# A change to a kernel

A Trainium2 kernel in raw Bass. Each change is traced through the code before it is run; then its result is given, and at the end why.

## The inputs

From the reference program:

~~~python
D_MODEL = 1024
BATCH = 1
SEQ = 256
DEPTH = 2
N_A_LAYERS = DEPTH // 2
N_B_LAYERS = DEPTH - N_A_LAYERS
QB = 128
DA_HEAD_DIM = 64
DA_HEADS = D_MODEL // (2 * DA_HEAD_DIM)
DA_QK = DA_HEADS * 2 * DA_HEAD_DIM
DA_V = DA_HEADS * 2 * DA_HEAD_DIM
DA_IN = 2 * DA_QK + DA_V + DA_V
LAMBDA_INIT = tuple(0.8 - 0.6 * math.exp(-0.3 * l) for l in range(N_A_LAYERS))
SB_HEAD_DIM = 64
SB_HEADS = D_MODEL // SB_HEAD_DIM
SB_W = SB_HEADS * SB_HEAD_DIM
SB_IN = SB_W + SB_W
ROPE_THETA = 500000.0
ROT_DIM = DA_HEAD_DIM // 4
RMS_EPS = 1e-6
N_AB_LAYERS = (DEPTH + 1) // 2
N_C_LAYERS = DEPTH // 2
M_HEADS = 4
M_QK_DIM = 64
M_V_DIM = 128
M_CHUNK = 64
GATE_SOFTCAP = 15.0
G_HEADS = 4
G_K_DIM = 128
G_V_DIM = 128
G_CHUNK = 64
SHORT_CONV = 4
C_HEADS = 8
C_K_DIM = D_MODEL // C_HEADS
C_V_DIM = D_MODEL // C_HEADS
C_CHUNK = 32
D_FF = 2816
FFN_CONV = 3
EPS = 1e-6
M_QK = M_HEADS * M_QK_DIM
M_V = M_HEADS * M_V_DIM
G_QK = G_HEADS * G_K_DIM
G_V = G_HEADS * G_V_DIM
def setup_inputs(seed=0):
    out = dict(first_inputs(seed))
    for name, value in second_inputs(seed + 1).items():
        if name != "x":
            out[name + "_2"] = value
    return out
def setup_inputs(seed=0):
    import zlib
    import numpy as np
    out = dict(_drawn_inputs(seed))
    spreads = {}
    factors = {'a_q_norm': 3.567,
     'a_k_norm': 3.083,
     'a_lk2': 8.0,
     'a_subln': 2.781,
     'kv_norm': 4.094,
     'b_norm': 3.904,
     'norm_gains_2': 3.275,
     'ab_m_norm_2': 8.0,
     'ab_g_a_log_2': 8.0,
     'ab_g_dt_bias_2': 3.098,
     'ab_g_norm_2': 8.0,
     'c_lb_logits_2': 8.0,
     'c_norm_2': 8.0,
     'ffn_conv_b_2': 8.0}
    for name, (base, spread) in spreads.items():
        noise = np.random.default_rng([zlib.crc32(name.encode()), seed]).standard_normal(out[name].shape)
        drawn = base * np.exp(spread * noise) if base else spread * noise
        out[name] = __import__('jax').numpy.asarray(drawn.astype(out[name].dtype))
    for name, factor in factors.items():
        out[name] = (out[name] * factor).astype(out[name].dtype)
    return out
~~~

## The kernel

This version passes the check below. Parts that the changes do not touch are left out, as marked.

~~~python
import itertools
import math
import numpy as np
import concourse.bass as bass
from concourse import mybir
F32 = mybir.dt.float32
F32R = mybir.dt.float32r
I32 = mybir.dt.int32
ALU = mybir.AluOpType
ACT = mybir.ActivationFunctionType
AX = mybir.AxisListType
P = 128
D = 1024
S = 256
ST = S // P
KT = D // P
NC = 512
EPS = 1e-6
DA_HEADS, DA_DIM = 8, 64
SB_HEADS, SB_DIM = 16, 64
M_HEADS, G_HEADS, C_HEADS = 4, 4, 8
D_FF = 2816
FT = D_FF // P
# ... lines 24 to 29 left out
PK = 2
PIECE = PK * NC
RAW, SPLIT, AHEAD = 6, 3, 2
SCR = 13312
# ... lines 34 to 188 left out
class Engine:
    def __init__(self, nc, queue, name):
        self.queue, self.done, self.value = queue, nc.alloc_semaphore(f"{name}_done"), {}
# ... lines 192 to 194 left out
    def mark(self, *step):
        self.count += 1
        if step:
            self.value[step] = self.count
        return 1
    def also(self, *step):
        self.value[step] = self.count
    def wait_ge(self, other, *step):
        value = other.value.get(step, 1)
        if self.met.get(other.done.name, 0) < value:
            self.met[other.done.name] = value
            self.q.wait_ge(other.done, value)
def build(nc, a, out):
# ... lines 208 to 217 left out
    x_res = sb("x_res", ST, D)
# ... lines 219 to 228 left out
    u_t = (sb("u_hi", KT, S, dt=F32R), over_scr("u_lo", SCR - 2048, KT, S))
# ... lines 230 to 239 left out
    psum = nc.alloc_psum_tensor("psum", [P, 8, NC], F32)
    def c_(name, lo=0, hi=None):
# ... lines 242 to 277 left out
    def act_hi():
        i = act.turn
        act.turn += 1
        if i >= n_pieces:
            return
        act.q.wait_ge(arrived[i % RAW], 16 * (i // RAW + 1))
        if i >= SPLIT:
            act.wait_ge(pe, "used", i - SPLIT)
        act.q.activation(w_hi[i % SPLIT][:, :], raw[i % RAW][:, :], ACT.Copy).then_inc(act.done, act.mark("hi", i))
    def dve_lo():
        i = dve.turn
        dve.turn += 1
        if i >= n_pieces:
            return
        dve.wait_ge(act, "hi", i)
        dve.q.tensor_tensor(w_lo[i % SPLIT][:, :], raw[i % RAW][:, :], w_hi[i % SPLIT][:, :].bitcast(F32),
                            ALU.subtract).then_inc(dve.done, dve.mark("lo", i))
# ... lines 295 to 307 left out
    def tr(o, src, n=P):
        return pe.q.transpose(o, src, ident[0:n, 0:n])
    EV = ("ev0", "ev")
    def by_bank(steps):
        if len(steps) == 2:
# ... lines 313 to 327 stand in the diff
            for kk in range(PK):
                k = i * PK + kk
                if kind == "tokens":
# ... lines 331 to 336 stand in the diff
                                   [v[:, k, :] for v in src_t], k == 0 and f % 2 == 0, k == KT - 1)
            if b == 1:
                last.then_inc(pe.done, pe.mark("used", n))
            elif i == KT // PK - 1:
                last.then_inc(pe.done, pe.mark("half0", name, c))
        if i == KT // PK - 1:
            pe.also("half1", name, c)
    def pe_chunk(name, c, kind, src_t, u, pair, free=()):
        for i in range(4):
            pe_quarter(name, c, i, kind, src_t, u, pair, free)
    def token_products(n, i, t, src_t, bank):
        hi, lo = (view(w[n % SPLIT], 0, PK, NC) for w in (w_hi, w_lo))
        for kk in range(PK):
            k = i * PK + kk
            last = mm3(psum[:, bank, :], [v[:, k, t * P:(t + 1) * P] for v in src_t], (hi[:, kk, :], lo[:, kk, :]),
                       k == 0, k == KT - 1)
        return last
    def pe_last_quarters(name, c, src_t, u, pair):
        n2, _ = pe_take()
        pe.wait_ge(dve, u, "lo", 2)
        token_products(n2, 2, 0, src_t, 2 * pair)
        n3, _ = pe_take()
        pe.wait_ge(dve, u, "lo", 3)
        token_products(n3, 3, 0, src_t, 2 * pair).then_inc(pe.done, pe.mark("half0", name, c))
        token_products(n2, 2, 1, src_t, 2 * pair + 1).then_inc(pe.done, pe.mark("used", n2))
        token_products(n3, 3, 1, src_t, 2 * pair + 1).then_inc(pe.done, pe.mark("used", n3))
        pe.also("half1", name, c)
    def act_token_half(name, c, dst, pair, norm=None):
        act.wait_ge(pe, "half0", name, c)
        scale = 1.0
        if norm:
            act.wait_ge(act, "rstd", norm, 0)
            scale = norm_rstd[norm][0]
        act.q.activation(dst[:, 0], psum[:, 2 * pair, :], ACT.Copy, scale=scale).then_inc(
            act.done, act.mark("ev", name, c))
    def dve_token_half(name, c, dst, pair, norm=None):
        dve.wait_ge(pe, "half1", name, c)
        if norm:
            dve.wait_ge(act, "rstd", norm, 1)
            dve.q.tensor_scalar(dst[:, 1], psum[:, 2 * pair + 1, :], norm_rstd[norm][1], None, ALU.mult).then_inc(
                dve.done, dve.mark("ev", name, c))
        else:
            dve.q.tensor_copy(dst[:, 1], psum[:, 2 * pair + 1, :]).then_inc(dve.done, dve.mark("ev", name, c))
    def act_feature_half(name, c, dst, pair, scale=1.0):
        act.wait_ge(pe, "half0", name, c)
        act.q.activation(dst[:, 0:2, :], psum[:, 2 * pair, :].rearrange("p (f t) -> p f t", f=2), ACT.Copy,
                         scale=scale).then_inc(act.done, act.mark("ev", name, c))
    def dve_feature_half(name, c, dst, pair, scale=1.0):
# ... lines 385 to 390 left out
    def act_rstd(sums, n, dst, *step, eps=eps1):
        act.wait_ge(pool, "eps")
        act.q.activation(dst, sums, ACT.Ln, scale=1.0 / n, bias=eps).then_inc(act.done, act.mark("ln", *step))
        act.wait_ge(act, "ln", *step)
        act.q.activation(dst, dst, ACT.Exp, scale=-0.5).then_inc(act.done, act.mark("rstd", *step))
    norm_sums = {n: [tiny(1) for _ in range(ST)] for n in ("na", "nb", "n00", "n02", "n10", "n12")}
    norm_rstd = {n: [tiny(1) for _ in range(ST)] for n in norm_sums}
    def act_rms_tile(name, x_ready, t):
        sums, rstd = norm_sums[name], norm_rstd[name]
        if x_ready:
            act.wait_ge(dve, x_ready, "x0", t)
            act.wait_ge(dve, x_ready, "x", t)
        act.q.activation(normed[:, t, :], x_res[:, t, :], ACT.Square, accum_out=sums[t]).then_inc(
# ... lines 404 to 411 left out
    def dve_rms_diag(name):
        for t in range(ST):
            dve.wait_ge(act, "rstd", name, t)
            last = dve.q.tensor_scalar(rms_diag[:, t, :], ident, norm_rstd[name][t], None, ALU.mult)
        last.then_inc(dve.done, dve.mark("rms_diag", name))
    def pe_rms_row(name, bank, *free):
        pe.wait_ge(dve, "rms_diag", name)
        for step in free:
# ... lines 420 to 426 left out
    def dve_feature_rms(name, c, dst, pair, scale, norm):
        dve.wait_ge(dve, "rms_row", norm)
        for b in range(2):
            dve.wait_ge(pe, f"half{b}", name, c)
            dve.q.scalar_tensor_tensor(dst[:, 2 * b:2 * b + 2, :],
                                       psum[:, 2 * pair + b, :].rearrange("p (f t) -> p f t", f=2), scale,
                                       rms_row.unsqueeze(1).broadcast_to([P, 2, S]), ALU.mult, ALU.mult).then_inc(
                dve.done, dve.mark(EV[b], name, c))
    def pe_feature(name, src, kk, ready, bank=None):
        b = 4 + kk if bank is None else bank
        for step in ready:
            pe.wait_ge(*step)
        for j in range(2):
            for t in range(ST):
# ... lines 441 to 446 stand in the diff
        for (hi, lo), gain in dsts:
            for j in range(2):
                last = act.q.activation(hi[:, 2 * kk + j, :], psum[:, b, j * S:(j + 1) * S], ACT.Copy,
                                        scale=gain(2 * kk + j) if gain else 1.0)
        last.then_inc(act.done, act.mark("hi", name, kk))
    def dve_feature(name, kk, dsts, bank=None):
        b = 4 + kk if bank is None else bank
        dve.wait_ge(act, "hi", name, kk)
        for (hi, lo), gain in dsts:
            for j in range(2):
                k, x = 2 * kk + j, psum[:, b, j * S:(j + 1) * S]
                if gain:
                    last = dve.q.scalar_tensor_tensor(lo[:, k, :], x, gain(k), hi[:, k, :].bitcast(F32), ALU.mult,
                                                      ALU.subtract)
                else:
                    last = dve.q.tensor_tensor(lo[:, k, :], x, hi[:, k, :].bitcast(F32), ALU.subtract)
        last.then_inc(dve.done, dve.mark(name, "lo", kk))
    def pe_features(name, src, ready, free):
        for kk in range(KT // 2):
            pe_feature(name, src, kk, ready(kk) + free(kk))
    def act_features(name, dsts):
        for kk in range(KT // 2):
            act_feature(name, kk, dsts)
    def dve_features(name, dsts):
        for kk in range(KT // 2):
# ... lines 472 to 478 left out
        for step in ready:
# ... lines 480 to 484 left out
    def dve_head_norm(name, dst, o, gates, heads, sq, ready):
        sums, rstd = head_sums[name], head_rstd[name]
        for step in ready:
            dve.wait_ge(*step)
        for t in range(ST):
            dve.q.tensor_tensor(dst[:, t], o[:, t], gates[:, t], ALU.mult).then_inc(dve.done, dve.mark("gated", name, t))
        for t in range(ST):
            dve.wait_ge(act, "square", name, t)
            dve.q.tensor_reduce(sums[:, t, :], sq[:, t], AX.X, ALU.add).then_inc(dve.done, dve.mark("sums", name, t))
        dve.wait_ge(act, "rstd", name)
# ... lines 495 to 498 left out
    def dve_add(name, c):
        for t in range(ST):
            dst = x_res[:, t, c * NC:(c + 1) * NC]
            dve.wait_ge(pe, f"half{t}", name, c)
            dve.q.tensor_tensor(dst, psum[:, 2 * c + t, :], dst, ALU.add).then_inc(
                dve.done, dve.mark(name, "x", t) if c else dve.mark(name, "x0", t))
    post_sums = {n: tiny(ST) for n in ("ab", "f0", "c", "f1")}
    post_rstd = {n: tiny(ST) for n in post_sums}
    ffn_sums = tiny(2, ST)
    def pool_post_gain(layer, which, *ready):
        for step in ready:
            pool.wait_ge(*step)
        gain = a["norm_gains_2"][layer, which, :].rearrange("(a n) -> a n", a=1).broadcast_to([P, D])
        pool.q.dma_start(post_gain, gain).then_inc(in_post_gain, 16)
    qk_gain, lam_in = (view(par, PAR[name][0], n, DA_DIM) for name, n in (("qk_gain", 2), ("lam_in", 4)))
    gate_bias, a_log, qk_col = (view(par, *PAR[name]) for name in ("gate_bias", "a_log", "qk_col"))
    def gain_of(name):
        return lambda k: col(name, k)
# ... lines 517 to 520 left out
        for kk in range(4):
            pe_feature("na", x_res, kk, [])
    NA = [(u_t, gain_of("a_norm"))]
    def act_start():
        act.q.dma_start(x_res[:, 0, :], a["x"][0, 0:P, :]).then_inc(in_x[0], 16)
# ... lines 526 to 550 left out
    def sp_program():
        sp.q.dma_start(x_res[:, 1, :], a["x"][0, P:2 * P, :]).then_inc(in_x[1], 16)
        sp.q.dma_start(cols[:, 0:8], a["cols"][:, 0:8]).then_inc(in_first, 16)
        for i in range(n_pieces):
# ... lines 555 to 557 left out
            if i >= RAW:
                sp.wait_ge(act, "hi", i - RAW)
# ... lines 560 to 571 left out
        sp.q.dma_start(out[0, 0:P, :], x_res[:, 0, :]).then_inc(out_written, 16)
        sp.wait_ge(dve, "f1", "x", 1)
        sp.q.dma_start(out[0, P:2 * P, NC:D], x_res[:, 1, NC:D]).then_inc(out_written, 16)
# ... lines 575 to 613 left out
    def act_a_gates(c):
        for b in range(2):
            act.wait_ge(pe, f"half{b}", "A", c)
            act.q.activation(a_chunk(c)[:, b], psum[:, b, :], ACT.Silu, scale=norm_rstd["na"][b]).then_inc(
# ... lines 618 to 635 left out
    def pe_a_turn(c):
# ... lines 637 to 646 left out
        last.then_inc(pe.done, pe.mark("A.turned", c))
    def act_a_square(c):
        for step in evicted("A", c):
# ... lines 650 to 659 left out
    def act_a_turned(c):
        act.wait_ge(pe, "A.turned", c)
        act.q.activation(a_feat(c)[:, :, 0:P], b4(A_TURN_BANK[c]), ACT.Copy, scale=qk_col[:, c % 2:c % 2 + 1]).then_inc(
            act.done, act.mark("A.qkT", c))
    def dve_a_turned(c):
        dve.wait_ge(pe, "A.turned", c)
        dve.q.tensor_scalar(a_feat(c)[:, :, P:S], b4(A_TURN_BANK[c] + 1), qk_col[:, c % 2:c % 2 + 1], None,
                            ALU.mult).then_inc(dve.done, dve.mark("A.qkT", c))
    def dve_a_sum(c):
        dve.wait_ge(act, "A.qk_sq", c)
        dve.q.tensor_reduce(qk_sum[:, c], qk_sq[c % 2].rearrange("p t (g d) -> p t g d", d=DA_DIM), AX.X,
                            ALU.add).then_inc(dve.done, dve.mark("A.qk_sum", c))
    def dve_a_rope(c):
        x = a_groups(c)
        if c % 2:
            dve.wait_ge(act, "rstd", "A.qk", c)
# ... lines 676 to 680 left out
        for i, part in enumerate((t1, t2, t1, t2)):
# ... lines 682 to 686 left out
        dve.q.tensor_tensor(t2, parts[:, 2], parts[:, 3], ALU.add).then_inc(dve.done, dve.mark("A.rope", c))
# ... lines 688 to 718 left out
        for step in evicted("A", 4 + h // 4):
# ... lines 720 to 728 left out
    def act_a_mixed(h):
# ... lines 730 to 732 left out
        act.q.activation(mixed_t[h % 2], bt[:, 0:3 * P], ACT.Copy).then_inc(act.done, act.mark("A.mixT", h))
# ... lines 734 to 745 left out
    def dve_a_peak(h):
        z, sc, g = h % 2, sets[h % 2], 2 * (h % 4)
        dve.wait_ge(pe, "A.scores", h)
        if h % 4 == 0:
            dve.wait_ge(act, "rstd", "A.qk", 2 * (h // 4))
# ... lines 751 to 787 left out
    def dve_a_pair_sum(e):
        dve.wait_ge(act, "A.ao_sq", e)
        dve.q.tensor_reduce(ao_sum[:, e], head_sq[e % 2].rearrange("p t (h n) -> p t h n", n=P), AX.X,
                            ALU.add).then_inc(dve.done, dve.mark("A.ao_sum", e))
# ... lines 792 to 796 left out
    def dve_a_pair_norm(e):
        dve.wait_ge(act, "rstd", "A.ao", e)
# ... lines 799 to 805 left out
    def pe_a_out(n):
        c, i = A_FIRST[n]
        free = [[(act, "A.mixT", DA_HEADS - 1), (dve, "A.out", DA_HEADS - 1)]] if c else by_bank(a_evicted(7))
# ... lines 809 to 818 left out
        for step in range(DA_HEADS + 2):
# ... lines 820 to 845 left out
        for kk in range(2):
            pe_nb_feature(kk)
        pe_a_out(7)
    def act_a():
# ... lines 850 to 860 left out
        act.q.activation(causal_r[:, 2 * P:], c_("causal_neg"), ACT.Copy).then_inc(act.done, act.mark("A.causal"))
# ... lines 862 to 878 left out
        for step in range(DA_HEADS + 2):
# ... lines 880 to 927 left out
        for kk in range(2):
# ... lines 929 to 977 left out
        for step in range(DA_HEADS + 2):
# ... lines 979 to 1094 left out
        i, bank = hp % 2, 2 + hp % 2
        pe.wait_ge(act, "B.stick", hp)
        for step in evicted("B", 4) + evicted("B", 5):
# ... lines 1098 to 1217 left out
        for step in b_evicted(1) + b_evicted(3) + [(dve, "nb2", "lo", 3)]:
            pe.wait_ge(*step)
        for step in range(2):
# ... lines 1221 to 1223 left out
        for step in range(2, HP + 1):
# ... lines 1225 to 1262 left out
        for step in range(2, HP + 1):
# ... lines 1264 to 1281 left out
        for kk in range(2):
# ... lines 1283 to 1308 left out
        for step in range(2, HP + 1):
# ... lines 1310 to 1391 left out
    AB_FREE = {0: [[(dve, "Bo", "x0", 0)], [(dve, "Bo", "x0", 1)]], 1: [[(dve, "Bo", "x", 0)], [(dve, "Bo", "x", 1)]]}
    def pe_ab_quarter(c, i):
        free = AB_FREE.get(c) or by_bank(ab_evicted(5 if c == 6 else c - 2))
# ... lines 1395 to 1437 left out
        act.q.activation(a_pos, a_pos, ACT.Exp, scale=-1.0).then_inc(act.done, act.mark("AB.a_exp"))
# ... lines 1439 to 1512 left out
    def act_tap3(c):
        tiles, taps, stride, base = CONV[c]
        act.wait_ge(dve, "ev", "AB", c)
        for f in range(4):
            act.q.activation(cv[:, tiles + f, :], raw_cv[c % 2][:, f, :], ACT.Copy,
                             scale=col(taps, 3 * stride + base + f)).then_inc(act.done, act.mark("tap3", c, f))
    def dve_taps_of(c, fs):
        tiles, taps, stride, base = CONV[c]
        for tap in (2, 1, 0):
            back = 3 - tap
            for f in fs:
# ... lines 1524 to 1527 left out
                dst = cv[:, tiles + f, :]
# ... lines 1529 to 1532 left out
    def act_v_product(n):
# ... lines 1534 to 1539 left out
        for f in range(4):
            last = act.q.activation(taps_out[n % 2][:, f, :], raw_cv[0][:, f, :], ACT.Copy,
                                    scale=col(taps, (2 - n) * stride + base + f))
        last.then_inc(act.done, act.mark("AB.product", n))
    def pool_v_add(n):
# ... lines 1545 to 1548 left out
        dst = gv[:, :, n + 1:]
# ... lines 1550 to 1587 left out
        act.q.activation(ln_rk, ln_rk, ACT.Copy, scale=-0.5).then_inc(act.done, act.mark("AB.ln_rk"))
# ... lines 1589 to 1746 left out
    def dve_xx(i):
        for q in range(2):
            dve.wait_ge(pe, "AB.xy", i, q)
            dst = xb[:, q].rearrange("p x j n -> p (x j n)")
# ... lines 1751 to 1778 left out
        for step in ab_evicted(4):
# ... lines 1780 to 1797 left out
        act.q.activation(dm, dm, ACT.Exp, scale=-1.0).then_inc(act.done, act.mark("AB.dm"))
# ... lines 1799 to 1881 left out
    def act_g_rstd(t):
        rstd = head_rstd["G"][:, t, :]
# ... lines 1884 to 1886 left out
        act.q.activation(rstd, rstd, ACT.Exp, scale=-0.5).then_inc(act.done, act.mark("rstd", "G", t))
    def dve_g_heads(t):
        dve.wait_ge(act, "rstd", "G", t)
# ... lines 1890 to 1927 left out
    def act_n(t):
        act.wait_ge(pe, "AB.n", t)
        act.wait_ge(pe, "AB.cx", LAST, 1)
        act.q.activation(v_new[:, t], b4(6), ACT.Copy).then_inc(act.done, act.mark("AB.n", t))
# ... lines 1932 to 1941 left out
    def act_state():
        act.wait_ge(pe, "AB.state")
        act.q.activation(state, b4(7), ACT.Copy).then_inc(act.done, act.mark("AB.state"))
    def act_o0():
        act.wait_ge(pe, "AB.o", 0)
        act.q.activation(o_raw[:, 0], b4(4), ACT.Copy).then_inc(act.done, act.mark("AB.o", 0))
# ... lines 1948 to 1952 left out
    def dve_ks():
# ... lines 1954 to 1959 left out
        dve.q.tensor_tensor(rhs[:, 1], rhs[:, 1], tmp, ALU.subtract).then_inc(dve.done, dve.mark("AB.rhs1"))
# ... lines 1961 to 1978 left out
    def dve_o1():
        dve.wait_ge(pe, "AB.o", 1)
        dve.wait_ge(dve, "AB.qs")
        dve.q.tensor_tensor(o_raw[:, 1], o_raw[:, 1], b4(4), ALU.add).then_inc(dve.done, dve.mark("AB.o", 1))
    def pe_mix0(n):
        c, i = A_OUT[n]
        free = by_bank(ab_evicted(6)) if c else [[(dve, "yab", "lo", 0)], [(dve, "yab", "lo", 1)]]
# ... lines 1986 to 1990 left out
        for kk in range(2, 4):
# ... lines 1992 to 2069 left out
    def act_ab():
# ... lines 2071 to 2078 left out
        act.wait_ge(act, "rstd", "n00", 1)
# ... lines 2080 to 2125 left out
        act.q.activation(v1[:, 0, :, 0:P], b4(0), ACT.Copy, scale=norm_rstd["n00"][0]).then_inc(
# ... lines 2127 to 2141 left out
        for b in range(2):
            act.wait_ge(pe, f"half{b}", "AB", 5)
            act.q.activation(o_gate[:, b], psum[:, 2 + b, :], ACT.Tanh, scale=half_rstd[:, b:b + 1]).then_inc(
# ... lines 2145 to 2159 left out
        for b in range(2):
            act.wait_ge(pe, f"half{b}", "AB", 6)
            act.q.activation(g_gate[:, b], psum[:, 2 + b, :], ACT.Silu, scale=norm_rstd["n00"][b]).then_inc(
# ... lines 2163 to 2300 left out
    mix_gained = view(scr, 4096, ST, D)
# ... lines 2302 to 2306 left out
    def dve_mix_gain(l, c, t):
        cs = slice(c * NC, (c + 1) * NC)
        dve.wait_ge(pe, f"half{t}", f"mix{l}", c)
        dve.q.tensor_tensor(mix_gained[:, t, cs], psum[:, 2 * c + t, :], post_gain[:, cs], ALU.mult).then_inc(
            dve.done, dve.mark("mix_gain", l, c, t))
    def act_mix_first(l, y):
        act.wait_ge(pe, "turned", y, 3)
        act_mix_square(l, 0, 0)
        act.wait_ge(dve, "mix_gain", l, 0, 1)
        act_mix_square(l, 0, 1)
        act.wait_ge(act, "mix_sq", l, 0, 1)
        act.q.activation(mix_part, mix_sums[:, 0, :], ACT.Identity, scale=1.0 / D, bias=eps1).then_inc(
# ... lines 2319 to 2324 left out
    def act_mix_end(l, name):
        rstd = post_rstd[name]
        act.wait_ge(act, "mix_part", l)
        for t in range(ST):
            act_mix_square(l, 1, t)
            act.wait_ge(act, "mix_sq", l, 1, t)
            act.q.activation(rstd[:, t:t + 1], mix_sums[:, 1, t:t + 1], ACT.Ln, scale=1.0 / D,
                             bias=mix_part[:, t:t + 1]).then_inc(act.done, act.mark("ln", name, t))
            act.wait_ge(act, "ln", name, t)
            act.q.activation(rstd[:, t:t + 1], rstd[:, t:t + 1], ACT.Exp, scale=-0.5).then_inc(
                act.done, act.mark("rstd", name, t))
            if t == 0:
                act_hi()
    def act_n2_square(l, name, t):
        norm = f"n{l}2"
        act.wait_ge(dve, name, "x0", t)
        act.wait_ge(dve, name, "x", t)
        act.q.activation(normed[:, t, :], x_res[:, t, :], ACT.Square, accum_out=norm_sums[norm][t]).then_inc(
            act.done, act.mark("square", norm, t))
        act.wait_ge(act, "square", norm, t)
        act_rstd(norm_sums[norm][t], D, norm_rstd[norm][t], norm, t)
    def dve_mix_end(l, name):
        for t in range(ST):
# ... lines 2348 to 2370 stand in the diff
    silu = [view(scr, 1024 + i * S, S) for i in range(2)]
    prod = [view(scr, 1536 + i * S, S) for i in range(2)]
# ... lines 2373 to 2388 stand in the diff
                        last = mm(psum[:, bank, 0:S], lo[:, i, kk, :], u_f[0][:, k, :], False, k == KT - 1, True)
            last.then_inc(pe.done, pe.mark("used", n))
        pe.also("up", l, j)
    def act_up(l, j):
        bank = 2 * (j % 2)
# ... lines 2394 to 2396 left out
        act.q.activation(up_sum[j % 2], psum[:, bank:bank + 2, 0:S], ACT.Copy).then_inc(act.done, act.mark("up", l, j))
    def dve_up_sum(l, j):
        bank = 2 * (j % 2)
        dve.wait_ge(act, "up", l, j)
        dve.q.tensor_tensor(up_sum[j % 2], psum[:, bank:bank + 2, S:2 * S], up_sum[j % 2], ALU.add).then_inc(
            dve.done, dve.mark("up_read", l, j))
        dve.wait_ge(dve, "rms_row", f"n{l}2")
        dve.wait_ge(dve, "up_read", l, j)
        dve.q.tensor_tensor(up_sum[j % 2], up_sum[j % 2], rms_row.unsqueeze(1).broadcast_to([P, 2, S]),
                            ALU.mult).then_inc(dve.done, dve.mark("up_sum", l, j))
    def act_taps(l, j):
# ... lines 2408 to 2410 left out
        for i in range(2):
            last = act.q.activation(conv[j % 2][:, i, :], up_sum[j % 2][:, i, :], ACT.Identity,
                                    scale=col(f"tap2_{l}", j + i * FT), bias=col(f"bias_{l}", j + i * FT))
        last.then_inc(act.done, act.mark("tap2", l, j))
    def dve_taps(l, j):
        dve.wait_ge(act, "tap2", l, j)
        for i, tap in ((0, 1), (1, 1), (0, 0), (1, 0)) if j < FT - 1 else ((0, 1), (0, 0), (1, 1), (1, 0)):
# ... lines 2418 to 2420 left out
            dve.q.scalar_tensor_tensor(conv[j % 2][:, i, back:], up_sum[j % 2][:, i, 0:S - back],
                                       col(f"tap{tap}_{l}", j + i * FT), conv[j % 2][:, i, back:], ALU.mult,
                                       ALU.add).then_inc(dve.done, dve.mark(f"tap{tap}", l, j, i))
# ... lines 2424 to 2436 left out
    def act_hid(l, j):
# ... lines 2438 to 2440 left out
        act.q.activation(hid[j % HIDDEN][0][:, :], prod[j % 2], ACT.Copy).then_inc(act.done, act.mark("hid", l, j))
    def dve_hid(l, j):
        dve.wait_ge(act, "hid", l, j)
        dve.q.tensor_tensor(hid[j % HIDDEN][1][:, :], prod[j % 2], hid[j % HIDDEN][0][:, :].bitcast(F32),
                            ALU.subtract).then_inc(dve.done, dve.mark("hid", l, j))
# ... lines 2446 to 2449 left out
    def pe_down(l, j):
# ... lines 2451 to 2456 left out
        pe.also("down", l, j)
    def pe_down_ends(l):
        n0, _ = pe_take()
        pe.wait_ge(dve, "hid", l, FT - 2)
        for c in range(2):
            down_tile(n0, FT - 2, 0, c)
        n1, _ = pe_take()
        pe.wait_ge(dve, "hid", l, FT - 1)
        for c in range(2):
            down_tile(n1, FT - 1, 0, c).then_inc(pe.done, pe.mark("ffn", l, 0, c))
        for c in range(2):
            last = down_tile(n0, FT - 2, 1, c)
        last.then_inc(pe.done, pe.mark("used", n0))
        pe.also("down", l, FT - 2)
        down_tile(n1, FT - 1, 1, 0).then_inc(pe.done, pe.mark("ffn", l, 1, 0))
        down_tile(n1, FT - 1, 1, 1).then_inc(pe.done, pe.mark("used", n1))
        pe.also("down", l, FT - 1)
        pe.also("ffn", l, 1, 1)
    def pe_ffn(l, name, free):
        norm = f"n{l}2"
# ... lines 2477 to 2483 stand in the diff
                pe_down(l, j - FFN_LAG)
# ... lines 2485 to 2492 stand in the diff
        act_n2_square(l, name, 1)
        act.q.preload_act_table_set("silu_and_others")
        for j in range(FT):
            if j > FFN_LAG:
                act_hi()
# ... lines 2498 to 2504 left out
                act_hid(l, j - 1)
        act_silu(l, FT - 1)
        act_hi()
        act_hi()
        act_hid(l, FT - 1)
# ... lines 2510 to 2518 stand in the diff
        dve_lo()
        dve_rms_diag(norm)
        dve_lo()
        dve_rms_row(norm, 7)
        for j in range(FT):
            if j > FFN_LAG:
                dve_lo()
            if j:
                dve_lo()
            dve_up_sum(l, j)
            if j >= 1:
                dve_prod(l, j - 1)
            dve_lo()
            dve_taps(l, j)
            if j >= 1:
                dve_hid(l, j - 1)
        dve_lo()
        dve_prod(l, FT - 1)
        dve_lo()
        dve_hid(l, FT - 1)
        dve_lo()
        dve_ffn_end(l)
# ... lines 2541 to 2552 left out
    def dve_ffn_gain(l, t, c):
        cs = slice(c * NC, (c + 1) * NC)
        dve.wait_ge(act, "square", f"f{l}", t, c)
        dve.q.tensor_tensor(ffn_gained[:, t, cs], ffn_out[:, t, cs], post_gain[:, cs], ALU.mult).then_inc(
            dve.done, dve.mark("times_gain", f"f{l}", t, c))
    def dve_ffn_sum(l, t):
        for c in range(2):
            dve.wait_ge(act, "square", f"f{l}", t, c)
        dve.q.tensor_tensor(post_sums[f"f{l}"][:, t:t + 1], ffn_sums[:, 0, t:t + 1], ffn_sums[:, 1, t:t + 1],
                            ALU.add).then_inc(dve.done, dve.mark("post_sum", f"f{l}", t))
    def dve_ffn_add(l, t, c):
        cs = slice(c * NC, (c + 1) * NC)
        dve.wait_ge(act, "rstd", f"f{l}", t)
        dve.wait_ge(dve, "times_gain", f"f{l}", t, c)
        dve.q.scalar_tensor_tensor(x_res[:, t, cs], ffn_gained[:, t, cs], post_rstd[f"f{l}"][:, t:t + 1],
                                   x_res[:, t, cs], ALU.mult, ALU.add).then_inc(
            dve.done, dve.mark(f"f{l}", "x" if c else "x0", t))
    def dve_ffn_end(l):
        dve.q.wait_ge(in_post_gain, 16 * (2 * l + 2))
        dve_ffn_gain(l, 0, 0)
# ... lines 2573 to 2584 stand in the diff
    YC = [(y_t, gain_of("c_norm"))]
    cq, ck = feat[:, 0:8, :], feat[:, 8:16, :]
    fe, ex, rc = view(scr, 0, 8, S), view(scr, 2048, 8, S), view(scr, 4096, 8, S)
    qd = scr[:, 6144:8192]
    kd_f = ck.rearrange("p h s -> p (h s)")
    whole = {1: scr[:, 0:2048], 2: big[:, 7168:8192]}
# ... lines 2591 to 2598 left out
    def heads_of(g):
        return slice(4 * g, 4 * g + 4)
    def group_cols(g):
        return slice(g * NC, (g + 1) * NC)
    def c_dst(c):
# ... lines 2604 to 2613 stand in the diff
        dve.wait_ge(dve, "ev", "C", g)
        dve.q.tensor_scalar(fe[:, hs, :], fe[:, hs, :], -40.0, None, ALU.max).then_inc(dve.done, dve.mark("C.f", g))
    def act_c_ex(g):
        hs = heads_of(g)
        act.wait_ge(dve, "C.f", g)
        act.q.activation(ex[:, hs, :], fe[:, hs, :], ACT.Exp, scale=-1.0).then_inc(act.done, act.mark("C.ex", g))
# ... lines 2620 to 2623 left out
    def act_c_gates_end(g):
        hs = heads_of(g)
        act.wait_ge(act, "C.ln", g)
        act.q.activation(rc[:, hs, :], rc[:, hs, :], ACT.Exp, scale=-1.0).then_inc(act.done, act.mark("C.rc", g))
# ... lines 2628 to 2631 left out
    def dve_c_gate(g):
        dve.wait_ge(dve, "C.k", g)
        for h in range(4 * g, 4 * g + 4):
            last = dve.q.scalar_tensor_tensor(fe[:, h, :], ck[:, h, :], lb[:, h:h + 1], rc[:, h, :], ALU.mult, ALU.add)
# ... lines 2636 to 2725 left out
    def dve_c_right(i, g):
# ... lines 2727 to 2731 left out
        dst = c_pair(qd, n, g, 1)
        dve.q.tensor_tensor(dst, dst, c_whole(n, g, 0), ALU.mult).then_inc(dve.done, dve.mark("C.right", i, g))
    def dve_c_left(i, g):
# ... lines 2735 to 2737 left out
        dst = c_pair(kd_f, n, g, 0)
        dve.q.tensor_tensor(dst, dst, c_whole(n, g, 1), ALU.mult).then_inc(dve.done, dve.mark("C.left", i, g))
    def dve_c_kept(i, g):
# ... lines 2741 to 2746 left out
        dst = group_near(g).rearrange("p j (b two n) -> p j b two n", two=2, n=n)[:, :, :, 1, :]
        mask = c_("near", 16 * i, 16 * (i + 1)).rearrange("p (b n) -> p b n", n=n)
        src = psum[:, c_bank(i, g), 0:128].rearrange("p (j b n) -> p j b n", j=8, n=n)
        dve.q.copy_predicated(dst, mask.bitcast(I32).unsqueeze(1).broadcast_to([P, 8, 16 // n, n]), src).then_inc(
# ... lines 2751 to 2754 left out
        for lo in range(0, P, NEAR):
# ... lines 2756 to 2768 left out
    def act_c_att1(g):
        act.wait_ge(pe, "C.level", len(LEVELS), g)
        act.q.activation(att1[:, heads_of(g), :], b4(c_bank(len(LEVELS), g)), ACT.Copy).then_inc(
# ... lines 2772 to 2775 left out
        for step in c_evicted(4 + g):
# ... lines 2777 to 2792 left out
    def dve_c_sums(g):
        dve.wait_ge(act, "C.sq", g, 1)
        dve.q.tensor_reduce(head_sums["C"][:, :, heads_of(g)], c_sq[g], AX.X, ALU.add).then_inc(
# ... lines 2796 to 2799 left out
    def dve_c_heads(g):
        dve.wait_ge(act, "rstd", "C", g)
# ... lines 2802 to 2805 left out
    def act_c_gate(g):
        c = 6 + g
        for b in range(2):
            act.wait_ge(pe, f"half{b}", "C", c)
            act.q.activation(c_dst(c)[:, b], psum[:, 2 * (c % 2) + b, :], ACT.Silu, scale=norm_rstd["n10"][b]).then_inc(
                act.done, act.mark(EV[b], "C", c))
    def dve_c_gated(g):
        dve.wait_ge(act, "ev", "C", 6 + g)
        dve.wait_ge(dve, "C.heads", g)
        y = normed[:, :, group_cols(g)]
        dve.q.tensor_tensor(y, y, cg[:, :, group_cols(g)], ALU.mult).then_inc(dve.done, dve.mark("C.y", g))
    def pe_mix1(n):
# ... lines 2818 to 2833 stand in the diff
                pe_rms_row("n10", 7, (dve, "n10", "lo", 3))
            if s == 13:
                pe_c_diag(0)
            if 13 <= s <= 20:
                pe_c_step(s - 13, 0)
# ... lines 2839 to 2848 left out
                    pe_feature("yc", normed, kk, [(dve, "C.y", 0)])
        for n in range(6):
            pe_mix1(n)
            if n == 2:
                for kk in range(2, 4):
# ... lines 2854 to 2863 stand in the diff
        act_rms_tile("n10", "f0", 1)
        for s in range(32):
            if s >= 2:
                act_hi()
            if s in (4, 8):
# ... lines 2869 to 2903 left out
        for n in range(7):
# ... lines 2905 to 2907 left out
                act.q.preload_act_table_set("natural_log_exp_and_others")
            elif n == 3:
                act_feature("yc", 2, YC)
                act_feature("yc", 3, YC)
            elif n == 5:
# ... lines 2913 to 2921 stand in the diff
            if s in (12, 16):
                dve_c_q_ev(s // 4 - 3)
            elif s in (13, 17):
                dve_c_q(s // 4 - 3)
            if 14 <= s <= 20:
# ... lines 2927 to 2935 left out
            if s == 1:
                dve_rms_diag("n10")
            elif s == 3:
                dve_rms_row("n10", 7)
# ... lines 2940 to 2972 left out
    def pool_c():
        pool_post_gain(1, 1, (dve, "times_gain", "f0", 1, 1))
        pool.wait_ge(dve, "n10", "lo", 0)
# ... lines 2976 to 2978 left out
    def pe_program():
# ... lines 2980 to 2983 left out
        pe_ffn(0, "ab", features_read("yab"))
        pe_c()
        pe_ffn(1, "c", features_read("yc"))
    def act_program():
# ... lines 2988 to 2991 left out
        act_ffn(0, "ab")
        act_c()
        act_ffn(1, "c")
        act.wait_ge(dve, "f1", "x0", 1)
        act.q.dma_start(out[0, P:2 * P, 0:NC], x_res[:, 1, 0:NC]).then_inc(out_written, 16)
    def dve_program():
        dve_start()
# ... lines 2999 to 3007 stand in the diff
        pool_ffn(0, "ab")
        pool_c()
        pool_ffn(1, "c")
    def all_programs():
        pe_program()
# ... lines 3013 to 3017 left out
    for engine in (pe, act, dve, pool, sp):
        engine.begin(engine.queue)
    all_programs()
def kernel(**inputs):
# ... lines 3022 to 3028 left out
    aps = {name[3:]: nc.dram_tensor(name, arr.shape, mybir.dt.from_np(arr.dtype), kind="ExternalInput").ap()
           for name, arr in arrays.items()}
    out = nc.dram_tensor("out_x", (1, S, D), F32, kind="ExternalOutput").ap()
# ... lines 3032 to 3034 left out
~~~

## The check

Each version is built for the chip and then run in the instruction-level simulator with its race detector on. The run must end, and the outputs must be finite and agree with the reference within bounds. A version can fail by a data race, a semaphore race, a deadlock, NaN or inf, wrong values, a read of memory that it has not written, or a refusal by the build. The simulator fills memory that was never written with NaN and refuses most reads of bytes that still belong to an earlier tile. The race detector takes semaphore waits and drains, with what follows from them, as order. Queue order serves between TensorE's matmuls and transposes, except in the row-tile case below; on another engine it does not order a compute instruction's write after an earlier compute instruction's read, whatever the distance. It also counts as data races, when nothing orders them, two engines on one PSUM bank and 32-partition quadrant, reads included; two matmuls from different row tiles of one tiling mode into one bank and quadrant; and two Pool instructions in which different Q7 cores both read or both write the same 16 partitions, the cores being counted from each operand's start partition. A wait on an engine's compute instruction covers its earlier compute instructions. Most reads of SBUF or PSUM bytes last written under another tensor's name are refused, padding included.

## Change 1, to the kernel above

~~~diff
--- before.py
+++ after.py
@@ -313,15 +313,18 @@
             return steps[0:1], steps[1:2]
         (e, _, name, c), = steps
         return [(e, "ev0", name, c)], [(e, "ev", name, c)]
-    def pe_quarter(name, c, i, kind, src_t, u, pair, free=(), free1=()):
+    def pe_quarter(name, c, i, kind, src_t, u, pair, free=(), free1=(), first=False, between=None):
         banks = [2 * pair, 2 * pair + 1]
         n, s = pe_take()
         hi, lo = (view(w[s], 0, PK, NC) for w in (w_hi, w_lo))
-        pe.wait_ge(dve, u, "lo", i)
+        if not first:
+            pe.wait_ge(dve, u, "lo", i)
         if i == 0:
             for step in free:
                 pe.wait_ge(*step)
         for b in range(2):
+            if b == 1 and between:
+                between()
             if i == 0 and b == 1:
                 for step in free1:
                     pe.wait_ge(*step)
@@ -331,6 +334,8 @@
                     last = mm3(psum[:, banks[b], :], [v[:, k, b * P:(b + 1) * P] for v in src_t],
                                (hi[:, kk, :], lo[:, kk, :]), k == 0, k == KT - 1)
                 else:
+                    if first:
+                        pe.wait_ge(dve, u, "lo", i, kk)
                     for f in (2 * b, 2 * b + 1):
                         fs = slice(f * P, (f + 1) * P)
                         last = mm3(psum[:, banks[b], (f % 2) * S:(f % 2 + 1) * S], (hi[:, kk, fs], lo[:, kk, fs]),
@@ -441,6 +446,19 @@
                 last = tr(psum[:, b, (j * ST + t) * P:(j * ST + t + 1) * P],
                           src[:, t, (2 * kk + j) * P:(2 * kk + j + 1) * P])
         last.then_inc(pe.done, pe.mark("turned", name, kk))
+    def act_feature_each(name, kk, dst, gain):
+        act.wait_ge(pe, "turned", name, kk)
+        for j in range(2):
+            act.q.activation(dst[0][:, 2 * kk + j, :], psum[:, 4 + kk, j * S:(j + 1) * S], ACT.Copy,
+                             scale=gain(2 * kk + j)).then_inc(act.done, act.mark("hi", name, kk, j))
+    def dve_feature_each(name, kk, dst, gain):
+        for j in range(2):
+            k = 2 * kk + j
+            dve.wait_ge(act, "hi", name, kk, j)
+            dve.q.scalar_tensor_tensor(dst[1][:, k, :], psum[:, 4 + kk, j * S:(j + 1) * S], gain(k),
+                                       dst[0][:, k, :].bitcast(F32), ALU.mult, ALU.subtract).then_inc(
+                dve.done, dve.mark(name, "lo", kk, j))
+        dve.also(name, "lo", kk)
     def act_feature(name, kk, dsts, turned=None, bank=None):
         b = 4 + kk if bank is None else bank
         act.wait_ge(pe, "turned", turned or name, kk)
@@ -2348,23 +2366,40 @@
             dve.wait_ge(act, "mix_sq", l, 1, t)
             dve_mix_gain(l, 1, t)
             dve.wait_ge(act, "rstd", name, t)
+            if t == ST - 1:
+                for kk in range(3):
+                    dve_mix_join(l, name, kk)
+                return
             for c in range(2):
                 cs = slice(c * NC, (c + 1) * NC)
                 dve.wait_ge(dve, "mix_gain", l, c, t)
                 dve.q.scalar_tensor_tensor(x_res[:, t, cs], mix_gained[:, t, cs], post_rstd[name][:, t:t + 1],
                                            x_res[:, t, cs], ALU.mult, ALU.add).then_inc(
                     dve.done, dve.mark(name, "x" if c else "x0", t))
+    def dve_mix_join(l, name, kk):
+        t, cs = ST - 1, slice(kk * S, (kk + 1) * S)
+        dve.wait_ge(dve, "mix_gain", l, kk // 2, t)
+        dve.q.scalar_tensor_tensor(x_res[:, t, cs], mix_gained[:, t, cs], post_rstd[name][:, t:t + 1],
+                                   x_res[:, t, cs], ALU.mult, ALU.add).then_inc(dve.done, dve.mark(name, "join", kk))
+        if kk % 2:
+            dve.also(name, "x" if kk == 3 else "x0", t)
+    def pe_x_turn(norm, t, kk):
+        for j in range(2):
+            k = 2 * kk + j
+            last = tr(psum[:, 4 + kk, (j * ST + t) * P:(j * ST + t + 1) * P], x_res[:, t, k * P:(k + 1) * P])
+        if t == ST - 1:
+            last.then_inc(pe.done, pe.mark("turned", norm, kk))
     def pe_n2_features(l, name, free):
-        for t in range(ST):
-            for kk in range(KT // 2):
-                pe.wait_ge(dve, name, "x" if kk // 2 else "x0", t)
-                for step in free(kk):
-                    pe.wait_ge(*step)
-                for j in range(2):
-                    k = 2 * kk + j
-                    last = tr(psum[:, 4 + kk, (j * ST + t) * P:(j * ST + t + 1) * P], x_res[:, t, k * P:(k + 1) * P])
-                if t == ST - 1:
-                    last.then_inc(pe.done, pe.mark("turned", f"n{l}2", kk))
+        for kk in range(KT // 2):
+            pe.wait_ge(dve, name, "x" if kk // 2 else "x0", 0)
+            for step in free(kk):
+                pe.wait_ge(*step)
+            pe_x_turn(f"n{l}2", 0, kk)
+        for kk in range(3):
+            pe_n2_last(l, name, kk)
+    def pe_n2_last(l, name, kk):
+        pe.wait_ge(dve, name, "join", kk)
+        pe_x_turn(f"n{l}2", ST - 1, kk)
     u_both = over_scr("u_both", SCR - 4096, KT, 2, S)
     u_f = (u_both[:, :, 0, :], u_both[:, :, 1, :])
     conv = [view(scr, i * 512, 2, S) for i in range(2)]
@@ -2373,16 +2408,21 @@
     up_sum = [view(scr, 2048 + HIDDEN * 512 + i * 512, 2, S) for i in range(2)]
     ffn_out = psum[:, 4:8, :].rearrange("p (t b) n -> p t (b n)", t=ST)
     ffn_gained = view(scr, 0, ST, D)
-    def pe_up(l, j):
+    def pe_up(l, j, name):
         for part in range(2):
             n, s = pe_take()
             hi, lo = (view(w[s], 0, 2, KT // 2, P) for w in (w_hi, w_lo))
             if j >= 2:
                 pe.wait_ge(dve, "up_read", l, j - 2)
             for pair in range(2):
-                pe.wait_ge(dve, f"n{l}2", "lo", 2 * part + pair)
+                if part + pair:
+                    pe.wait_ge(dve, f"n{l}2", "lo", 2 * part + pair)
+                if j == 0 and part == 0 and pair == 1:
+                    pe_n2_last(l, name, 3)
                 for i in range(2):
                     for kk in (2 * pair, 2 * pair + 1):
+                        if part + pair == 0:
+                            pe.wait_ge(dve, f"n{l}2", "lo", 0, kk)
                         k, bank = part * KT // 2 + kk, 2 * (j % 2) + i
                         mm(psum[:, bank, :], hi[:, i, kk, :], u_both[:, k, :, :].rearrange("p a s -> p (a s)"), k == 0,
                            False, True)
@@ -2477,7 +2517,7 @@
         pe_n2_features(l, name, free)
         for j in range(FT + FFN_LAG - 2):
             if j < FT:
-                pe_up(l, j)
+                pe_up(l, j, name)
             if j == 0:
                 pe_rms_row(norm, 7, (dve, norm, "lo", 3))
             if j >= FFN_LAG:
@@ -2485,8 +2525,9 @@
         pe_down_ends(l)
     def act_ffn(l, name):
         norm = f"n{l}2"
-        for kk in range(4):
-            if kk == 2:
+        act_feature_each(norm, 0, u_f, gain_of(norm))
+        for kk in range(1, 4):
+            if kk == 3:
                 act_n2_square(l, name, 0)
             act_feature(norm, kk, [(u_f, gain_of(norm))])
         act_hi()
@@ -2510,9 +2551,11 @@
         act.q.preload_act_table_set("natural_log_exp_and_others")
         act_hi()
         act_ffn_end(l)
-    def dve_ffn(l):
+    def dve_ffn(l, name):
         norm = f"n{l}2"
-        for kk in range(4):
+        dve_feature_each(norm, 0, u_f, gain_of(norm))
+        dve_mix_join(l, name, 3)
+        for kk in range(1, 4):
             dve_feature(norm, kk, [(u_f, gain_of(norm))])
             if kk == 1:
                 dve_lo()
@@ -2573,12 +2616,27 @@
         dve_ffn_sum(l, 0)
         dve_ffn_gain(l, 0, 1)
         dve_ffn_add(l, 0, 0)
-        dve_ffn_gain(l, 1, 0)
-        dve_ffn_sum(l, 1)
         dve_ffn_add(l, 0, 1)
-        dve_ffn_add(l, 1, 0)
-        dve_ffn_gain(l, 1, 1)
-        dve_ffn_add(l, 1, 1)
+        if l == 0:
+            dve_ffn_sum(l, 1)
+            dve_ffn_gain(l, 1, 0)
+            dve_ffn_join(l, 0)
+            dve_ffn_gain(l, 1, 1)
+        else:
+            dve_ffn_gain(l, 1, 0)
+            dve_ffn_sum(l, 1)
+            dve_ffn_gain(l, 1, 1)
+            dve_ffn_add(l, 1, 0)
+            dve_ffn_add(l, 1, 1)
+    def dve_ffn_join(l, kk):
+        t, cs = ST - 1, slice(kk * S, (kk + 1) * S)
+        dve.wait_ge(act, "rstd", f"f{l}", t)
+        dve.wait_ge(dve, "times_gain", f"f{l}", t, kk // 2)
+        dve.q.scalar_tensor_tensor(x_res[:, t, cs], ffn_gained[:, t, cs], post_rstd[f"f{l}"][:, t:t + 1],
+                                   x_res[:, t, cs], ALU.mult, ALU.add).then_inc(
+            dve.done, dve.mark(f"f{l}", "join", kk))
+        if kk % 2:
+            dve.also(f"f{l}", "x" if kk == 3 else "x0", t)
     def pool_ffn(l, x):
         pool_post_gain(l, 3, (dve, x, "x", 0), (dve, x, "x", 1))
     N10 = [(u_t, gain_of("n10"))]
@@ -2604,10 +2662,20 @@
         return (ci if c < 6 else cg)[:, :, group_cols(c % 2)]
     def c_evicted(c):
         return [(dve, "ev", "C", c)] if c < 4 else [(act, "ev", "C", c)] if c >= 6 else evicted("C", c)
+    def pe_c_turns():
+        pe.wait_ge(dve, "f0", "join", 1)
+        pe_x_turn("n10", 1, 1)
+        for kk in (2, 3):
+            pe.wait_ge(dve, "times_gain", "f0", 1, kk % 2)
+            pe.wait_ge(dve, "f0", "x", 0)
+            pe_x_turn("n10", 0, kk)
+            pe.wait_ge(dve, "f0", "join", kk)
+            pe_x_turn("n10", 1, kk)
     def pe_c_quarter(n):
         c = n // 4
         free = [[(dve, "up_read", 0, FT - 2), (dve, "up_read", 0, FT - 1)]] if c < 2 else by_bank(c_evicted(c - 2))
-        pe_quarter("C", c, n % 4, "features" if c < 4 else "tokens", u_t, "n10", c % 2, *free)
+        pe_quarter("C", c, n % 4, "features" if c < 4 else "tokens", u_t, "n10", c % 2, *free,
+                   first=c == 0 and n % 4 < 1, between=pe_c_turns if n == 0 else None)
     def dve_c_f(g):
         hs = heads_of(g)
         dve_feature_rms("C", g, fe[:, hs, :], g, 1.0, "n10")
@@ -2818,16 +2886,12 @@
         c, i = A_OUT[n]
         pe_quarter("mix1", c, i, "tokens", y_t, "yc", c, *by_bank(c_evicted(6 + c)))
     def pe_c():
-        for c in range(2):
-            for t in range(ST):
-                for kk in (2 * c, 2 * c + 1):
-                    pe.wait_ge(dve, "times_gain", "f0", kk // 2, kk % 2)
-                    pe.wait_ge(dve, "f0", "x" if c else "x0", t)
-                    for j in range(2):
-                        last = tr(psum[:, 4 + kk, (j * ST + t) * P:(j * ST + t + 1) * P],
-                                  x_res[:, t, (2 * kk + j) * P:(2 * kk + j + 1) * P])
-                    if t == ST - 1:
-                        last.then_inc(pe.done, pe.mark("turned", "n10", kk))
+        for kk in range(2):
+            pe.wait_ge(dve, "times_gain", "f0", 0, kk)
+            pe.wait_ge(dve, "f0", "x0", 0)
+            pe_x_turn("n10", 0, kk)
+        pe.wait_ge(dve, "f0", "join", 0)
+        pe_x_turn("n10", 1, 0)
         for s in range(32):
             pe_c_quarter(s)
             if s == 2:
@@ -2854,10 +2918,10 @@
                     pe_feature("yc", normed, kk, [(dve, "C.y", 1)])
         pe_last_quarters("mix1", 1, y_t, "yc", 1)
     def act_c():
-        for kk in range(4):
+        act_feature_each("n10", 0, u_t, gain_of("n10"))
+        act_hi()
+        for kk in range(1, 4):
             act_feature("n10", kk, N10)
-            if kk == 1:
-                act_hi()
         act_hi()
         act_rms_tile("n10", "f0", 0)
         act_hi()
@@ -2913,9 +2977,11 @@
                 act_mix_first(1, "yc")
         act_mix_end(1, "c")
     def dve_c():
-        dve_feature("n10", 0, N10)
+        dve_feature_each("n10", 0, u_t, gain_of("n10"))
+        for kk in range(1, 4):
+            dve_ffn_join(0, kk)
+        dve_lo()
         dve_feature("n10", 1, N10)
-        dve_lo()
         dve_feature("n10", 2, N10)
         dve_feature("n10", 3, N10)
         for s in range(32):
@@ -2999,9 +3065,9 @@
         dve_a()
         dve_b()
         dve_ab()
-        dve_ffn(0)
+        dve_ffn(0, "ab")
         dve_c()
-        dve_ffn(1)
+        dve_ffn(1, "c")
     def pool_program():
         pool_start()
         pool_ab()
~~~

### Trace

1. The hunks in order.
 - `pe_quarter` gains `first` and `between`. With `first`, the wait on `(u,"lo",i)` becomes `(u,"lo",i,kk)` inside the features branch, and `between()` runs before bank pass b=1.
 - New `act_feature_each`/`dve_feature_each` process bank 4+kk in halves j=0,1, with steps `("hi",name,kk,j)` and `(name,"lo",kk,j)`.
 - `dve_mix_end` splits tile 1 of x_res into 256-column joins 0 to 2 and returns. `dve_mix_join`, `pe_x_turn` and `pe_n2_last` are new, and `pe_n2_features` is reordered.
 - `pe_up` takes `name`, waits per half for pair 0, and turns kk=3 before pair 1 of j=0.
 - `act_ffn`/`dve_ffn` use the per-half routines for kk=0. Join 3 moves into `dve_ffn`.
 - `dve_ffn_end` is reordered and `dve_ffn_join` is added.
 - `pe_c_turns` is new. `pe_c`, `act_c` and `dve_c` use the split, with banks 4 to 7.
 - The call `dve_ffn(l, name)` follows the new signature.

2. Does `first` keep the order for weights and features? Quarter 0 of chunk 0 has i=0, so k = 0, 1 for kk = 0, 1. The wait is `pe.wait_ge(dve, u, "lo", i, kk)`, and `dve_feature_each("n10", 0, ...)` marks `(name, "lo", 0, j)` for k = 2*0+j. The indices match. Chunk 0 is of kind "features" (`"features" if c < 4`), so the branch holding the wait is the one taken.

3. Do the joins cover tile 1? Join kk writes columns 256kk to 256kk+255. `dve.also(name, "x" if kk == 3 else "x0", t)` gives x0 after columns 0 to 511 and x after all 1024. `pe_x_turn` for kk reads k = 2kk and 2kk+1, which are columns 256kk to 256kk+255, and PE waits for join kk. Join kk needs `mix_gain` of c = kk // 2, which it waits for. The `return` comes at t = 1, the last trip. These agree.

4. Can the FFN start hang? PE runs t=0 turns 0 to 3, then joins 0 to 2 with their turns, then `pe_up(0)`: lo (0,0), lo (0,1), lo 1, then join 3.
 - DVE runs feature_each 0, join 3, feature 1, `dve_lo`, feature 2.
 - ACT runs each 0, features 1 and 2, then the square of tile 0 and feature 3.
 - Feature 3 needs turned 3, which needs lo 1 and join 3, both ahead of anything waiting on feature 3.
 - The weight take of `pe_up(0)` now precedes turn 3. A `dve_lo` between features 1 and 2 is reachable without turn 3. The body of `pe_take` and the calls that set how far the split runs ahead are left out, so this link is not fully printed. No cycle shows.

5. Can the C start hang? PE turns kk 0 and 1 of tile 0, then join 0 and its turn, then quarter 0's first bank pass on lo (0,0) and (0,1), then `pe_c_turns`. DVE runs feature_each 0, joins 1 to 3, `dve_lo`, feature 1. Joins 1 to 3 need only `rstd` and `times_gain` of f0 tile 1, both requested before. ACT's first `act_hi` comes before feature 1 and waits for the use of the piece three back. The exact piece number there depends on left-out calls. Nothing printed closes a loop.

6. Are banks 4 to 7 free for the turns in C? `ffn_out` maps t=0 to banks 4, 5 and t=1 to banks 6, 7. Turns 0 and 1 wait on `("times_gain","f0",0,kk)`, turns 2 and 3 on `("times_gain","f0",1,kk % 2)`. Each gain waits for ACT's square of the same piece, so both readers are finished.

7. Is join 3's late read of `mix_gained` (scr from 4096) overwritten? The FFN scratch is first written by `act_up`, which follows PE's "up". PE passed `pe_n2_last(l, name, 3)` before completing that, so the write follows join 3. `u_both` lies at 9216 to 13311, away from it. The order comes from PE's wait on lo 1, which the DVE raises after join 3.

8. Now the split features in one bank. ACT runs, for kk=0:
`act.q.activation(dst[0][:, 2 * kk + j, :], psum[:, 4 + kk, j * S:(j + 1) * S], ...)` for j = 0 and j = 1, each with its own increment and no wait between. DVE runs, for j = 0:
`dve.wait_ge(act, "hi", name, kk, j)` and then a read of `psum[:, 4 + kk, j * S:(j + 1) * S]`.
 With S = 256 and a bank of 512 fp32, both halves are in bank 4: columns 0 to 255 and 256 to 511, on all 128 partitions, hence all four quadrants. Say ACT's j=0 raises its count to v and j=1 raises it to v+1. DVE's first read waits for v only.

9. Does anything order ACT's j=1 read against DVE's j=0 read? ACT's j=1 waits for nothing after `pe.wait_ge`-fed "turned" 0, and DVE's j=0 does not wait for v+1. A reverse order would need ACT to wait for DVE's lo (kk,0), and no such line exists. The two reads are free to overlap. As the Trainium skill states on PSUM bank collisions, two engines on one bank and quadrant at once collide even when both only read and touch disjoint columns, with wrong data for the readers. The check counts that too.

10. Is this how the older code met it? `act_feature` marks `("hi", name, kk)` once, on its last activation, and `dve_feature` waits for that before its first read. Both halves are read by ACT before DVE touches the bank. The new pair of routines removes that wait for kk=0. It is first reached in FFN layer 0, again at `act_feature_each("n10", 0, ...)`, and again in FFN layer 1.

11. Remaining places. DVE's STT has one PSUM tensor, an SBUF pointer scalar (`gain(k)`) and an SBUF tensor, the same operand kinds as `dve_feature`. In `dve_ffn_end`, the layer-0 path issues `dve_ffn_sum(l, 1)` before join 0, which waits for rstd of tile 1, so that rstd's input is supplied. The layer-1 path keeps both adds of tile 1 with their marks.

12. Weighing. The one firm fault is the unordered pair of reads of bank 4 by ACT (second half) and DVE (first half), present whenever the split routines run and independent of left-out lines. The order of the weight split against PE rests on unprinted calls but shows no cycle. The expected first failure is a data race of the PSUM bank kind, in the first FFN.

Verdict before the run: it fails with a data race (chance of passing: 4 in 100).

### Result

The version failed with a data race.

~~~text
PsumBankConflict: PSUM bank conflict (core 0): DVE READ(psum) and the earlier Activation READ(psum) both use PSUM bank 4, partitions 0-31, and nothing orders them: the earlier instruction is Activation instruction #412 and engine DVE is only synchronized with Activation instructions through #411.
Prior Instruction I-7122 : ACT Activation out=[dt.float32r@u_both_67_set+512:[[4096, 128], [1, 256]]] in=[dt.float32@psum_set+2304:[[4096, 128], [1, 256]], 0, dt.float32@cols_set+34:[[768, 128], [1, 1]], 0] func=ActivationFunctionType.Copy  update:S[act_done]++1
Current Instruction I-9137 : DVE TensorScalarPtr wait:S[act_done]>=341 out=[dt.float32r@u_both_67_set+256:[[4096, 128], [1, 256]]] in=[dt.float32@psum_set+2048:[[4096, 128], [1, 256]], dt.float32@cols_set+33:[[768, 128], [1, 1]], dt.float32@u_both_67_set:[[4096, 128], [1, 256]]] op0=AluOpType.mult reverse0=False op1=AluOpType.subtract reverse1=False apply_transpose=False is_tensor_scalar_addr=False is_scalar_tensor_tensor=True is_tensor_tensor_scan=False negate_second_output=False  update:S[dve_done]++1
~~~

## Trying a fix

Steps 8 and 9 found it: Activation #412 (I-7122) reads `psum_set+2304`, half j=1, while DVE (I-9137) reads `psum_set+2048` after act_done>=341, synchronized only through #411. The DVE can wait for half 1 first; the other feature banks are occupied, and `dve_feature_each` serves every caller.

~~~diff
--- before.py
+++ after.py
@@ -453,7 +453,7 @@
                              scale=gain(2 * kk + j)).then_inc(act.done, act.mark("hi", name, kk, j))
     def dve_feature_each(name, kk, dst, gain):
+        dve.wait_ge(act, "hi", name, kk, 1)
         for j in range(2):
             k = 2 * kk + j
-            dve.wait_ge(act, "hi", name, kk, j)
             dve.q.scalar_tensor_tensor(dst[1][:, k, :], psum[:, 4 + kk, j * S:(j + 1) * S], gain(k),
                                        dst[0][:, k, :].bitcast(F32), ALU.mult, ALU.subtract).then_inc(
~~~

The wait covers both ACT reads of bank 4, so no DVE read can meet one, in either FFN or at the C start. ACT needs nothing from the DVE between its halves, so no cycle arises, and no count or space changes. PE keeps its two separate lo steps. The remaining risk is a fault hidden behind this one in the reordered joins or turns, likely only where left-out lines matter. Chance of passing: 86 in 100.

The patched version passed the check.

The pass confirms that the patch cures the fault on the simulator, and no hidden second fault appeared; the patched version was not run on a chip. The wait keeps both ACT reads of bank 4 ahead of the DVE's first. It gives up the overlap of ACT's second half with the DVE's first, but PE keeps its separate lo steps. The printed code shows no other place to mend.

## Why change 1 failed

The deciding rule is in the check and on the Trainium skill's PSUM page: two engines on one bank and quadrant conflict, reads included, even at disjoint columns. Before the change, the single mark on the last activation of `act_feature` kept `dve_feature` off the bank until ACT had finished with it.

On a chip the run could go wrong if the two reads overlap: the skill reports ScalarE-read with VectorE-read raising `PSUM_COLLISION` on trn2, colliding readers mostly getting wrong data. This kernel on a chip: not run.

The trace in hindsight. The forecast before the failing run was right, and steps 8 and 9 decided it. Step 9 misquotes one line: "waits for nothing after `pe.wait_ge`-fed "turned" 0"; the printed wait is `act.wait_ge(pe, "turned", name, kk)`. The conclusion is unaffected.

Steps 4 and 5 rest partly on left-out lines, `pe_take` and some split calls, as they say. Step 7 also does, unmarked: the lines of `act_up` before its activation are left out, and with them its wait. The failing run left these doubts unsettled. The patched version moves one DVE wait and reorders none of those calls; it ran to the end in the simulator, so neither start hangs there and no race showed on the late read of `mix_gained`.

To carry over. When a two-engine hand-off from one PSUM bank is split into finer steps, check that any two accesses by the two engines to the same bank and quadrant, reads included, are ordered one way or the other, or that the pieces sit in different banks or quadrants.
